# A change to a kernel

A Trainium2 kernel in Tile. Each change is traced through the code before it is run; then its result is given, and at the end why.

## The inputs

From the reference program:

~~~python
D_MODEL = 2048
BATCH = 1
SEQ = 256
DEPTH = 1
N_DIFF_HEADS = 8
DIFF_QK_DIM = 64
DIFF_V_DIM = 2 * DIFF_QK_DIM
N_DSA_HEADS = 8
DSA_HEAD_DIM = 128
N_IDX_HEADS = 16
IDX_DIM = 64
INDEX_TOPK = 256
D_FF = ((8 * D_MODEL // 3 + 255) // 256) * 256
ROPE_THETA = 500000.0
ROPE_FRACTION = 4
Q_BLOCK = 128
ADA_CHUNKS = 6
RMS_EPS = 1e-6
DIFF_Q = N_DIFF_HEADS * 2 * DIFF_QK_DIM
DIFF_K = N_DIFF_HEADS * 2 * DIFF_QK_DIM
DIFF_V = N_DIFF_HEADS * DIFF_V_DIM
DSA_Q = N_DSA_HEADS * DSA_HEAD_DIM
DSA_K = DSA_HEAD_DIM
DSA_V = DSA_HEAD_DIM
IDX_Q = N_IDX_HEADS * IDX_DIM
IDX_K = IDX_DIM
IDX_W = N_IDX_HEADS
PROJ_SIZES = (DIFF_Q, DIFF_K, DIFF_V, DSA_Q, DSA_K, DSA_V, IDX_Q, IDX_K, IDX_W)
PROJ_TOTAL = sum(PROJ_SIZES)
MIX_WIDTH = DIFF_V + N_DSA_HEADS * DSA_HEAD_DIM
kernel_name = "hybrid_diffattn_dsa_swiglu_adaln"
_drawn_inputs = setup_inputs
def setup_inputs(seed: int = 0) -> dict:
    key = jax.random.key(seed)
    ks = jax.random.split(key, 20)
    f32 = jnp.float32
    def nrm(k, shape, scale):
        return jax.random.normal(k, shape, f32) * scale
    def gain(k, shape):
        return 1.0 + 0.05 * jax.random.normal(k, shape, f32)
    x = jax.random.normal(ks[0], (BATCH, SEQ, D_MODEL), f32)
    c = jax.random.normal(ks[1], (BATCH, D_MODEL), f32)
    offset = jax.random.randint(ks[2], (BATCH, 1), 0, 1024, dtype=jnp.int32)
    positions = (jnp.arange(SEQ, dtype=jnp.int32)[None, :] + offset).astype(jnp.int32)
    return {
        "x": x,
        "c": c,
        "positions": positions,
        "w_ada": nrm(ks[3], (DEPTH, D_MODEL, ADA_CHUNKS * D_MODEL), 0.5 * D_MODEL ** -0.5),
        "b_ada": nrm(ks[4], (DEPTH, ADA_CHUNKS * D_MODEL), 0.02),
        "g_attn_pre": gain(ks[5], (DEPTH, D_MODEL)),
        "g_attn_post": gain(ks[6], (DEPTH, D_MODEL)),
        "g_ffn_pre": gain(ks[7], (DEPTH, D_MODEL)),
        "g_ffn_post": gain(ks[8], (DEPTH, D_MODEL)),
        "w_in": nrm(ks[9], (DEPTH, D_MODEL, PROJ_TOTAL), D_MODEL ** -0.5),
        "lambda_q1": nrm(ks[10], (DEPTH, DIFF_QK_DIM), 0.1),
        "lambda_k1": nrm(ks[11], (DEPTH, DIFF_QK_DIM), 0.1),
        "lambda_q2": nrm(ks[12], (DEPTH, DIFF_QK_DIM), 0.1),
        "lambda_k2": nrm(ks[13], (DEPTH, DIFF_QK_DIM), 0.1),
        "g_diff_sub": gain(ks[14], (DEPTH, DIFF_V_DIM)),
        "w_o": nrm(ks[15], (DEPTH, MIX_WIDTH, D_MODEL), MIX_WIDTH ** -0.5),
        "w_gate": nrm(ks[16], (DEPTH, D_MODEL, D_FF), D_MODEL ** -0.5),
        "w_up": nrm(ks[17], (DEPTH, D_MODEL, D_FF), D_MODEL ** -0.5),
        "w_down": nrm(ks[18], (DEPTH, D_FF, D_MODEL), D_FF ** -0.5),
    }
def setup_inputs(seed=0):
    import zlib
    import numpy as np
    out = dict(_drawn_inputs(seed))
    spreads = {}
    factors = {'g_attn_post': 3.584,
     'g_ffn_pre': 2.887,
     'g_ffn_post': 3.92,
     'lambda_q1': 8.0,
     'lambda_q2': 2.864,
     'g_diff_sub': 4.143}
    for name, (base, spread) in spreads.items():
        noise = np.random.default_rng([zlib.crc32(name.encode()), seed]).standard_normal(out[name].shape)
        drawn = base * np.exp(spread * noise) if base else spread * noise
        out[name] = __import__('jax').numpy.asarray(drawn.astype(out[name].dtype))
    for name, factor in factors.items():
        out[name] = (out[name] * factor).astype(out[name].dtype)
    return out
~~~

## The kernel

This version passes the check below.

~~~python
import math
from contextlib import ExitStack
import numpy as np
import concourse.bacc as _bacc
import concourse.bass as bass
import concourse.tile as tile
from concourse import mybir
from concourse.bass_utils import run_bass_kernel_spmd as _run
from concourse.masks import make_identity
from concourse._compat import with_exitstack
F32 = mybir.dt.float32
F32R = mybir.dt.float32r
I32 = mybir.dt.int32
BF16 = mybir.dt.bfloat16
AF = mybir.ActivationFunctionType
ALU = mybir.AluOpType
AX = mybir.AxisListType
PSUM = bass.MemoryType.PSUM
P = 128
S = 256
T = 2
D = 2048
KT = D // P
NPROJ = 5456
DFF = 5632
EPS = 1e-6
NEG = -(2.0 ** 100)
TOPK = min(256, S // 4)
C_DQ, C_DK, C_DV, C_SQ, C_SK, C_SV, C_IQ, C_IK, C_IW = (
    0, 1024, 2048, 3072, 4096, 4224, 4352, 5376, 5440)
LAM_INIT = 0.8 - 0.6 * math.exp(-0.3 * 0)
IDX_SCALE = (16 ** -0.5) * (64 ** -0.5)
INV_FREQ = [float(np.float32(500000.0 ** (-(2 * i) / 32.0))) for i in range(16)]
TWO_PI = 2.0 * math.pi
GROUPS = (1, 1, 2, 3, 4, 5)
GA_DVE = ()
F_DVE = ()
A_DVE = ()
RATE = (1, 2)
EARLY_F = False
ATT = 1
RAW = 5
WB = 3
AHEAD = 2
GF_EVERY = 2
NSPLIT = 2
CW1 = 6.28125
CW2 = 0.0019350051879882812
CW3 = TWO_PI - CW1 - CW2
@with_exitstack
def layer(ctx, tc, x, c, positions, w_ada, b_ada, g_attn_pre, g_attn_post, g_ffn_pre,
          g_ffn_post, w_in, lambda_q1, lambda_k1, lambda_q2, lambda_k2, g_diff_sub,
          w_o, w_gate, w_up, w_down, out):
    nc = tc.nc
    PE, DVE, ACT, POOL, SP = nc.tensor, nc.vector, nc.scalar, nc.gpsimd, nc.sync
    uid = [0]
    def nm(s):
        uid[0] += 1
        return f"{s}{uid[0]}"
    const = ctx.enter_context(tc.tile_pool(name="const", bufs=1))
    wp = ctx.enter_context(tc.tile_pool(name="wp", bufs=1))
    big = ctx.enter_context(tc.tile_pool(name="big", bufs=1))
    mmp = ctx.enter_context(tc.tile_pool(name="mmp", bufs=4, space=PSUM))
    trp = ctx.enter_context(tc.tile_pool(name="trp", bufs=3, space=PSUM))
    adp = ctx.enter_context(tc.tile_pool(name="adp", bufs=1, space=PSUM))
    def mm_bank():
        return mmp.tile([P, 512], F32, tag="mm", name=nm("mm"))
    def tr_bank():
        return trp.tile([P, 512], F32, tag="tr", name=nm("tr"))
    def ct(shape, name, dt=F32):
        return const.tile(shape, dt, tag=name, name=name)
    ident = ct([P, P], "ident")
    make_identity(nc, ident)
    ones = ct([P, P], "ones")
    POOL.memset(ones, 1.0)
    nhalf = ct([P, 8], "nhalf")
    POOL.memset(nhalf, -0.5)
    identb = ct([P, P], "identb", BF16)
    DVE.tensor_copy(identb, ident)
    M = ct([P, 384], "mask", BF16)
    POOL.memset(M, 0.0)
    for c0 in (0, 256):
        POOL.affine_select(out=M[:, c0:c0 + P], in_=M[:, c0:c0 + P], pattern=[[-1, P]],
                           compare_op=ALU.is_ge, fill=NEG, base=0, channel_multiplier=1)
    warm = ct([P, 1], "warm")
    ACT.activation(warm, nhalf[:, 0:1], AF.Silu)
    sel = ct([P, 2], "sel")
    for i in range(2):
        DVE.tensor_reduce(sel[:, i:i + 1], ident[:, i::32], axis=AX.X, op=ALU.add)
    b_rows = b_ada[0].rearrange("(r p) -> r p", p=P)
    R1 = ct([64, P], "rows1")
    SP.dma_start(R1[0:16], c[0].rearrange("(r p) -> r p", p=P))
    ACT.dma_start(R1[16:32], g_attn_pre[0].rearrange("(r p) -> r p", p=P))
    ACT.dma_start(R1[32:64], b_rows[0:32])
    xx = big.tile([P, 2, 4096], F32, tag="bigB", name="xx")
    xs = xx[:, 0, :].rearrange("p (t d) -> p t d", t=T)
    xT = xx[:, 1, :].rearrange("p (k q) -> p k q", k=KT)
    xd = x[0].rearrange("(t p) d -> p t d", p=P)
    for t in range(T):
        SP.dma_start(xs[:, t], xd[:, t])
    R2 = ct([49, P], "rows2")
    pos_i = ct([P, T], "pos_i", I32)
    def late_rows():
        SP.dma_start(R2[0:16], g_ffn_pre[0].rearrange("(r p) -> r p", p=P))
        SP.dma_start(R2[16:48], b_rows[48:80])
        SP.dma_start(R2[48:49], g_diff_sub[0:1])
        SP.dma_start(pos_i, positions[0].rearrange("(t p) -> p t", p=P))
    def to_cols(rows, n, name):
        tr = tr_bank()
        PE.transpose(tr[:, :n], rows, ident[:n, :n])
        o = ct([P, n], name)
        DVE.tensor_copy(o, tr[:, :n])
        return o
    cols = to_cols(R1, 64, "cols")
    gA, bA = cols[:, 16:32], cols[:, 32:64]
    csil = ct([P, KT], "csil")
    ACT.activation(csil, cols[:, 0:16], AF.Silu)
    c33 = ct([P, KT, 33], "c33")
    POOL.memset(c33, 0.0)
    DVE.tensor_copy(c33[:, :, 1], csil)
    def rstd(o, ss, n, width):
        t_ = const.tile([P, n], F32, tag=f"rs{n}", name=nm("rs"), bufs=2)
        DVE.tensor_scalar(t_, ss, 1.0 / width, EPS, op0=ALU.mult, op1=ALU.add)
        POOL.tensor_tensor(o, t_, nhalf[:, :n], op=ALU.pow)
    def wload(rows, k0, nk, c0, n):
        raw = wp.tile([P, 2048], F32, tag="raw", name=nm("raw"), bufs=RAW)
        rv = raw[:, :nk * n].rearrange("p (k n) -> p k n", n=n)
        SP.dma_start(rv, rows[k0 * P:(k0 + nk) * P, c0:c0 + n].rearrange("(k p) n -> p k n", p=P))
        parts = {}
        for a in range(0, nk, 2):
            m = min(2, nk - a)
            step = min(n, 1024 // m)
            for b in range(0, n, step):
                w = min(step, n - b)
                hi = wp.tile([P, 1024], F32R, tag="whi", name=nm("whi"), bufs=WB)
                lo = wp.tile([P, 1024], F32R, tag="wlo", name=nm("wlo"), bufs=WB)
                hv = hi[:, :m * w].rearrange("p (k n) -> p k n", n=w)
                lv = lo[:, :m * w].rearrange("p (k n) -> p k n", n=w)
                src = rv[:, a:a + m, b:b + w]
                ACT.activation(hv, src, AF.Copy)
                DVE.tensor_tensor(lv, src, hv.bitcast(F32), op=ALU.subtract)
                for i in range(m):
                    for q in range(0, w, 512):
                        e = min(q + 512, w)
                        parts[k0 + a + i, (b + q) // 512] = (hv[:, i, q:e], lv[:, i, q:e])
        return parts
    def mm3(ps, L, lk, t, whi, wlo, start, stop):
        hi, lo = L[:, 0, lk, t * P:(t + 1) * P], L[:, 1, lk, t * P:(t + 1) * P]
        PE.matmul(ps, lhsT=hi, rhs=whi, start=start, stop=False)
        PE.matmul(ps, lhsT=hi, rhs=wlo, start=False, stop=False)
        PE.matmul(ps, lhsT=lo, rhs=whi, start=False, stop=stop)
    ada_w = w_ada[0]
    modA = ct([P, 2, KT], "modA")
    modF = ct([P, 2, KT], "modF")
    units, loaded, used, after = [], [0], [0], []
    def ada_block(col0s, n, on_pe, finish, brow=None):
        st = {}
        kk = 2048 // n
        nu = KT // kk
        nb = len(col0s)
        def load(b, u):
            if u == 0 and (b == 0 or not on_pe):
                st["acc", b] = wp.tile([P, 512], F32, tag="aacc", name=nm("aacc"), bufs=2)
                if brow is not None:
                    if not on_pe:
                        POOL.memset(st["acc", b], 0.0)
                    SP.dma_start(st["acc", b][0:1], brow)
            raw = wp.tile([P, 2048], F32, tag="raw", name=nm("raw"), bufs=RAW)
            st[b, u] = raw.rearrange("p (k n) -> p k n", n=n)
            SP.dma_start(st[b, u], ada_w[u * kk * P:(u + 1) * kk * P, col0s[b]:col0s[b] + n]
                         .rearrange("(k p) n -> p k n", p=P))
        def use(b, u):
            if u == 0 and b == 0 and on_pe:
                st["ps"] = adp.tile([P, 512], F32, tag="ad", name=nm("ad"))
            for i in range(kk):
                k = u * kk + i
                w = st[b, u][:, i, :]
                if on_pe:
                    j = k % 4
                    extra = brow is not None and j == 0
                    PE.matmul(st["ps"][32 * j:32 * j + 32, :n], lhsT=c33[:, k, 1 - b:33 - b], rhs=w,
                              start=(b == 0 and k < 4), stop=(b == nb - 1 and k >= 12 and not extra),
                              tile_position=(0, 32 * j))
                    continue
                acc = st["acc", b][:, :n]
                if k == 0 and brow is None:
                    DVE.tensor_scalar(acc, w, csil[:, 0:1], None, op0=ALU.mult)
                else:
                    DVE.scalar_tensor_tensor(acc, w, csil[:, k:k + 1], acc, op0=ALU.mult, op1=ALU.add)
            if u == nu - 1 and b == nb - 1:
                if on_pe:
                    acc = st["acc", 0]
                    if brow is not None:
                        PE.matmul(st["ps"][0:32, :n], lhsT=ident[0:1, 0:32], rhs=acc[0:1, :n],
                                  start=False, stop=True, tile_position=(0, 0))
                    ACT.activation(acc[:, :n], st["ps"][:, :n], AF.Copy)
                    after.append(lambda: finish([acc]))
                else:
                    after.append(lambda: finish([st["acc", b] for b in range(nb)]))
        for b in range(nb):
            for u in range(nu):
                units.append((lambda b=b, u=u: load(b, u), lambda b=b, u=u: use(b, u)))
    def ada_loads():
        while loaded[0] < min(len(units), used[0] + AHEAD):
            units[loaded[0]][0]()
            loaded[0] += 1
    def ada_finish():
        while after:
            after.pop(0)()
    def ada_step(n=1):
        ada_finish()
        for _ in range(n):
            ada_loads()
            if used[0] < len(units):
                units[used[0]][1]()
                used[0] += 1
        ada_loads()
    def ada_until(n):
        if used[0] < n:
            ada_step(n - used[0])
        ada_finish()
    def ada_cols(dst, chunk, bcol, g, col, n, on_pe):
        m, k0 = n // P, col // P
        def finish(accs):
            ps = tr_bank()
            for i in range(m):
                if len(accs) == 1:
                    PE.matmul(ps[:, 2 * i:2 * i + 2], lhsT=accs[0][:, i * P:(i + 1) * P], rhs=sel,
                              start=True, stop=True)
                else:
                    for b in range(2):
                        PE.matmul(ps[:, 2 * i + b:2 * i + b + 1], lhsT=accs[b][:, i * P:(i + 1) * P],
                                  rhs=ones[:, 0:1], start=True, stop=True)
            d = dst[:, :, k0:k0 + m]
            DVE.tensor_tensor(d, ps[:, :2 * m].rearrange("p (m b) -> p b m", b=2),
                              bcol.rearrange("p (b k) -> p b k", b=2)[:, :, k0:k0 + m], op=ALU.add)
            DVE.scalar_tensor_tensor(d[:, 1], d[:, 1], 1.0, g[:, k0:k0 + m], op0=ALU.add, op1=ALU.mult)
        ada_block([chunk * D + col, (chunk + 1) * D + col], n, on_pe, finish)
    def ada_gate(G, chunk, col, on_pe):
        c0 = chunk * D + col
        def finish(accs):
            ps = tr_bank()
            PE.matmul(ps, lhsT=ones, rhs=accs[0], start=True, stop=True)
            DVE.tensor_tensor(G[:, col:col + 512], ps, G[:, col:col + 512], op=ALU.mult)
        ada_block([c0], 512, on_pe, finish, b_ada[0:1, c0:c0 + 512])
    ssx = ct([P, T], "ssx")
    rx = ct([P, T], "rx")
    for t in range(T):
        ACT.activation(xx[:, 1, 2048 * t:2048 * t + 2048], xs[:, t], AF.Square, accum_out=ssx[:, t:t + 1])
    rstd(rx, ssx, T, D)
    for t in range(T):
        DVE.tensor_scalar(xs[:, t], xs[:, t], rx[:, t:t + 1], None, op0=ALU.mult)
    for k0 in range(0, KT, 4):
        for t in range(T):
            tr = tr_bank()
            for i in range(4):
                PE.transpose(tr[:, i * P:(i + 1) * P], xs[:, t, (k0 + i) * P:(k0 + i + 1) * P], ident)
            ACT.activation(xT[:, k0:k0 + 4, t * P:(t + 1) * P],
                           tr.rearrange("p (k q) -> p k q", k=4), AF.Copy)
    def make_h(H, src, mod, k, qs=slice(0, S), lk=None, on_act=True):
        lk = k if lk is None else lk
        n = qs.stop - qs.start
        hf = wp.tile([P, S], F32, tag="hf", name=nm("hf"), bufs=2)
        hi, lo = H[:, 0, lk, qs], H[:, 1, lk, qs]
        if on_act:
            ACT.activation(hf[:, :n], src, AF.Identity, bias=mod[:, 0, k:k + 1], scale=mod[:, 1, k:k + 1])
            ACT.activation(hi, hf[:, :n], AF.Copy)
        else:
            ACT.activation(hi, src, AF.Identity, bias=mod[:, 0, k:k + 1], scale=mod[:, 1, k:k + 1])
            DVE.tensor_scalar(hf[:, :n], src, mod[:, 1, k:k + 1], mod[:, 0, k:k + 1],
                              op0=ALU.mult, op1=ALU.add)
        DVE.tensor_tensor(lo, hf[:, :n], hi.bitcast(F32), op=ALU.subtract)
    ph1 = ExitStack()
    pp = ph1.enter_context(tc.tile_pool(name="pp", bufs=1))
    PR = pp.tile([P, T, NPROJ], F32, tag="PR", name="PR")
    Hs = {}
    def group_h(gi, k0, nk):
        H = pp.tile([P, 2, max(GROUPS[gi % 2::2]), S], F32R, tag=f"h{gi % 2}", name=nm("h"))
        for k in range(nk):
            make_h(H, xT[:, k0 + k, :], modA, k0 + k, lk=k)
        Hs[gi] = H
    lam_t = ct([P, 2], "lam_t")
    nlam = ct([P, 1], "nlam")
    def rope(t, c0, heads, d):
        rot = d // 4
        f = rot // 2
        n = heads * rot
        xv = PR[:, t, c0:c0 + heads * d].rearrange("p (h d) -> p h d", d=d)[:, :, :rot] \
            .rearrange("p h (s f) -> p h s f", s=2)
        cst, snt = (cs8, sn8) if f == 8 else (cs, sn)
        m1 = pp.tile([P, P], F32, tag="rp1", name=nm("rp1"), bufs=1)
        m2 = pp.tile([P, P], F32, tag="rp2", name=nm("rp2"), bufs=1)
        v1 = m1[:, :n].rearrange("p (h s f) -> p h s f", s=2, f=f)
        v2 = m2[:, :n].rearrange("p (h s f) -> p h s f", s=2, f=f)
        DVE.tensor_tensor(v1, xv, cst[:, t, None, None, :].to_broadcast([P, heads, 2, f]), op=ALU.mult)
        for s in range(2):
            DVE.tensor_tensor(v2[:, :, s, :], xv[:, :, 1 - s, :],
                               snt[:, t, s, None, :].to_broadcast([P, heads, f]), op=ALU.mult)
        DVE.tensor_tensor(xv, v1, v2, op=ALU.add)
    score = pp.tile([P, 384], F32, tag="score", name="score")
    nsel = pp.tile([P, 384], F32, tag="nsel", name="nsel")
    nselb = pp.tile([P, 384], BF16, tag="nselb", name="nselb")
    iwS = pp.tile([P, T, 16], F32, tag="iwS", name="iwS")
    ikT = pp.tile([P, S], F32, tag="ikT", name="ikT")
    skT = pp.tile([P, S], F32, tag="skT", name="skT")
    SEG = (slice(0, 128), slice(128, 384))
    acc_started = [False]
    def idx_keys():
        ik2 = pp.tile([P, T, 2, 64], F32, tag="on", name="ik2", bufs=2)
        tr = tr_bank()
        for t in range(T):
            src = PR[:, t, C_IK:C_IK + 64]
            DVE.tensor_copy(ik2[:, t], src[:, None, :].to_broadcast([P, 2, 64]))
            DVE.tensor_scalar(iwS[:, t], PR[:, t, C_IW:C_IW + 16], IDX_SCALE, None, op0=ALU.mult)
            PE.transpose(tr[:, t * P:(t + 1) * P], ik2[:, t].rearrange("p a b -> p (a b)"), ident)
        DVE.tensor_copy(ikT, tr[:, :S])
    def to_T(dst_cols, copy_eng=None):
        tr = tr_bank()
        for i, (t, c0) in enumerate(dst_cols):
            PE.transpose(tr[:, i * P:(i + 1) * P], PR[:, t, c0:c0 + P], ident)
        n = len(dst_cols) * P
        o = pp.tile([P, 512], F32, tag="qT", name=nm("qT"), bufs=2)
        ACT.activation(o[:, :n], tr[:, :n], AF.Copy)
        return o
    def idx_pairs(p0):
        st = {}
        def s0():
            st["q"] = to_T([(0, C_IQ + p0 * P), (1, C_IQ + p0 * P),
                            (0, C_IQ + (p0 + 1) * P), (1, C_IQ + (p0 + 1) * P)])
        def pair(j):
            sc = [tr_bank() for _ in range(2)]
            for t in range(T):
                for i in range(2):
                    r = slice(64 * i, 64 * i + 64)
                    PE.matmul(sc[i][:, SEG[t]], lhsT=st["q"][r, (2 * j + t) * P:(2 * j + t + 1) * P],
                              rhs=ikT[r, :P * (t + 1)], start=True, stop=True)
            for i in range(2):
                rl = pp.tile([P, 384], F32, tag="pT", name=nm("rl"), bufs=2)
                ACT.activation(rl, sc[i][:, :384], AF.Relu)
                h = 2 * (p0 + j) + i
                for t in range(T):
                    w = iwS[:, t, h:h + 1]
                    if not acc_started[0]:
                        DVE.tensor_scalar(score[:, SEG[t]], rl[:, SEG[t]], w, None, op0=ALU.mult)
                    else:
                        DVE.scalar_tensor_tensor(score[:, SEG[t]], rl[:, SEG[t]], w,
                                                 score[:, SEG[t]], op0=ALU.mult, op1=ALU.add)
                acc_started[0] = True
        return [s0, lambda: pair(0), lambda: pair(1)]
    jobs, newjobs, active = [], [], []
    def attn_step(admit=1):
        for _ in range(admit):
            if jobs:
                active.append(jobs.pop(0))
        for j in list(active):
            j.pop(0)()
            if not j:
                active.remove(j)
    def top_k():
        m8 = pp.tile([P, T, 8], F32, tag="m8", name="m8")
        def head():
            tr = tr_bank()
            for t in range(T):
                PE.transpose(tr[:, t * P:(t + 1) * P], PR[:, t, C_SK:C_SK + P], ident)
            DVE.tensor_copy(skT, tr[:, :S])
            DVE.tensor_tensor(score, score, M, op=ALU.add)
        def rounds(r0):
            for r in range(r0, r0 + 2):
                for t in range(T):
                    src = (score if r == 0 else nsel)[:, SEG[t]]
                    DVE.max(m8[:, t], src)
                    DVE.match_replace(nsel[:, SEG[t]], m8[:, t], src, NEG)
        def tail():
            DVE.tensor_tensor(nsel, nsel, score, op=ALU.is_equal)
            DVE.tensor_scalar(nselb, nsel, NEG, None, op0=ALU.mult)
        return [head] + [lambda r=r: rounds(r) for r in range(0, TOPK // 8, 2)] + [tail]
    mixT = [None]
    mixed = set()
    def score_banks(mask, mms):
        sc = [tr_bank() for _ in range(2)]
        for i in range(2):
            PE.matmul(sc[i][:, :384], lhsT=identb, rhs=mask, start=True, stop=False)
        for t in range(T):
            for i in range(2):
                l, r = mms(i, t)
                PE.matmul(sc[i][:, SEG[t]], lhsT=l, rhs=r, start=False, stop=(t == T - 1))
        return sc
    def softmax_parts(sc, scale):
        s = pp.tile([P, 2, 384], F32, tag="sc", name=nm("s"), bufs=2)
        mx = pp.tile([P, 2, T], F32, tag="mx", name=nm("mx"), bufs=2)
        l = pp.tile([P, 2, T], F32, tag="l", name=nm("l"), bufs=2)
        for i in range(2):
            for t in range(T):
                DVE.tensor_reduce(mx[:, i, t:t + 1], sc[i][:, SEG[t]], axis=AX.X, op=ALU.max)
            DVE.tensor_scalar(mx[:, i], mx[:, i], -scale, None, op0=ALU.mult)
            for t in range(T):
                ACT.activation(s[:, i, SEG[t]], sc[i][:, SEG[t]], AF.Exp, bias=mx[:, i, t:t + 1],
                               scale=scale, accum_out=l[:, i, t:t + 1])
        return s, l
    def p_T(s2d):
        tr = tr_bank()
        for i in range(3):
            PE.transpose(tr[:, i * P:(i + 1) * P], s2d[:, i * P:(i + 1) * P], ident)
        o = pp.tile([P, 384], F32, tag="pT", name=nm("pT"), bufs=2)
        ACT.activation(o, tr[:, :384], AF.Copy)
        return o
    def dsa_pair(j):
        mt = mixT[0]
        c0 = C_SQ + 2 * j * P
        st = {}
        def s0():
            st["q"] = to_T([(0, c0), (1, c0), (0, c0 + P), (1, c0 + P)])
        def s1():
            qT = st["q"]
            sc = score_banks(nselb, lambda i, t: (qT[:, (2 * i + t) * P:(2 * i + t + 1) * P],
                                                  skT[:, :P * (t + 1)]))
            st["s"], st["l"] = softmax_parts(sc, 128 ** -0.5)
        def s2():
            s, l = st["s"], st["l"]
            DVE.reciprocal(l, l)
            for i in range(2):
                for t in range(T):
                    DVE.tensor_scalar(s[:, i, SEG[t]], s[:, i, SEG[t]], l[:, i, t:t + 1], None,
                                      op0=ALU.mult)
            st["p"] = [p_T(s[:, i]) for i in range(2)]
        def s3():
            o = tr_bank()
            v0, v1 = PR[:, 0, C_SV:C_SV + P], PR[:, 1, C_SV:C_SV + P]
            for i in range(2):
                pT, b = st["p"][i], 256 * i
                PE.matmul(o[:, b:b + P], lhsT=v0, rhs=pT[:, 0:128], start=True, stop=True)
                PE.matmul(o[:, b + P:b + 256], lhsT=v0, rhs=pT[:, 128:256], start=True, stop=False)
                PE.matmul(o[:, b + P:b + 256], lhsT=v1, rhs=pT[:, 256:384], start=False, stop=True)
            k = 8 + 2 * j
            ov = o.rearrange("p (k q) -> p k q", k=2)
            ACT.activation(mt[:, 0, k:k + 2, :], ov, AF.Copy)
            DVE.tensor_tensor(mt[:, 1, k:k + 2, :], ov, mt[:, 0, k:k + 2, :].bitcast(F32),
                              op=ALU.subtract)
            mixed.update((k, k + 1))
        return [s0, s1, s2, s3]
    def diff_head(h):
        mt = mixT[0]
        cq, ck, cv = C_DQ + h * P, C_DK + h * P, C_DV + h * P
        st = {}
        def s0():
            st["qk"] = to_T([(0, cq), (1, cq), (0, ck), (1, ck)])
        def s1():
            qk = st["qk"]
            sc = score_banks(M, lambda i, t: (qk[64 * i:64 * i + 64, t * P:(t + 1) * P],
                                              qk[64 * i:64 * i + 64, 256:256 + P * (t + 1)]))
            st["s"], st["l"] = softmax_parts(sc, 64 ** -0.5)
        def s2():
            s, l = st["s"], st["l"]
            rl = st["rl"] = pp.tile([P, 2, T], F32, tag="rcp", name=nm("rcp"), bufs=4)
            DVE.reciprocal(rl, l)
            w = pp.tile([P, T], F32, tag="w", name=nm("w"), bufs=2)
            DVE.scalar_tensor_tensor(w, l[:, 0, :], nlam, rl[:, 1, :], op0=ALU.mult, op1=ALU.mult)
            for t in range(T):
                DVE.scalar_tensor_tensor(s[:, 0, SEG[t]], s[:, 1, SEG[t]], w[:, t:t + 1],
                                         s[:, 0, SEG[t]], op0=ALU.mult, op1=ALU.add)
            st["a"] = p_T(s[:, 0])
        def s3():
            aT, rl = st["a"], st["rl"]
            v0, v1 = PR[:, 0, cv:cv + P], PR[:, 1, cv:cv + P]
            o = tr_bank()
            PE.matmul(o[:, 0:P], lhsT=aT[:, 0:128], rhs=v0, start=True, stop=True)
            PE.matmul(o[:, P:256], lhsT=aT[:, 128:256], rhs=v0, start=True, stop=False)
            PE.matmul(o[:, P:256], lhsT=aT[:, 256:384], rhs=v1, start=False, stop=True)
            on = st["on"] = pp.tile([P, T, P], F32, tag="on", name=nm("on"), bufs=2)
            ss = pp.tile([P, T], F32, tag="ss", name=nm("ss"), bufs=2)
            for t in range(T):
                ACT.activation(on[:, t], o[:, t * P:(t + 1) * P], AF.Square, scale=rl[:, 0, t:t + 1],
                               accum_out=ss[:, t:t + 1])
            rs = pp.tile([P, T], F32, tag="rsd", name=nm("rsd"), bufs=2)
            rstd(rs, ss, T, P)
            for t in range(T):
                DVE.tensor_scalar(on[:, t], o[:, t * P:(t + 1) * P], rl[:, 0, t:t + 1], rs[:, t:t + 1],
                                  op0=ALU.mult, op1=ALU.mult)
        def s4():
            tr = tr_bank()
            for t in range(T):
                PE.transpose(tr[:, t * P:(t + 1) * P], st["on"][:, t], ident)
            ACT.activation(mt[:, 0, h, :], tr[:, :S], AF.Copy, scale=g08)
            DVE.scalar_tensor_tensor(mt[:, 1, h, :], tr[:, :S], g08, mt[:, 0, h, :].bitcast(F32),
                                     op0=ALU.mult, op1=ALU.subtract)
            mixed.add(h)
        return [s0, s1, s2, s3, s4]
    Ga = big.tile([P, D], F32, tag="Ga", name="Ga")
    def attend(ci):
        c0 = ci * 512
        for t in range(T):
            if ci == 10:
                rope(t, C_IQ + 12 * 64, 5, 64)
            elif ci == 9:
                rope(t, C_IQ + 4 * 64, 8, 64)
            elif ci == 8:
                rope(t, C_IQ, 4, 64)
                rope(t, C_SK, 1, 128)
            elif ci in (6, 7):
                rope(t, c0, 4, 128)
            elif ci < 4:
                rope(t, c0, 8, 64)
        if ci == 10:
            idx_keys()
            newjobs.append(idx_pairs(6))
        elif ci == 9:
            newjobs.extend([idx_pairs(2), idx_pairs(4)])
        elif ci == 8:
            newjobs.extend([idx_pairs(0), top_k()])
        elif ci in (6, 7):
            newjobs.extend([dsa_pair(2 * (ci - 6) + j) for j in range(2)])
        elif ci in (2, 3):
            newjobs.extend([diff_head(4 * (ci - 2) + j) for j in range(4)])
    sizes = GROUPS
    need, k0 = [], 0
    for gi, nk in enumerate(sizes):
        k = k0
        while k < k0 + nk:
            w = next(w for w in (4, 2, 1) if w <= k0 + nk - k)
            ada_cols(modA, 0, bA, gA, k * P, w * P, gi not in A_DVE)
            k += w
        need.append(len(units))
        k0 += nk
    order = (0, 2, 4, 10, 9, 8, 1, 3, 5, 6, 7)
    while used[0] < need[0]:
        units[used[0]][0]()
        units[used[0]][1]()
        used[0] += 1
    loaded[0] = used[0]
    ada_finish()
    group_h(0, 0, sizes[0])
    late_rows()
    cols2 = to_cols(R2, 49, "cols2")
    gF, bF = cols2[:, 0:16], cols2[:, 16:48]
    g08 = ct([P, 1], "g08")
    DVE.tensor_scalar(g08, cols2[:, 48:49], 1.0 - LAM_INIT, None, op0=ALU.mult)
    invf = ct([P, 16], "invf")
    for i in range(16):
        POOL.memset(invf[:, i:i + 1], INV_FREQ[i])
    posf = ct([P, T], "posf")
    DVE.tensor_copy(posf, pos_i)
    ang = ct([P, T, 16], "ang")
    for t in range(T):
        DVE.tensor_scalar(ang[:, t], invf, posf[:, t:t + 1], None, op0=ALU.mult)
    turn_i = ct([P, T, 16], "turn_i", I32)
    turn = ct([P, T, 16], "turn")
    DVE.tensor_scalar(turn, ang, 1.0 / TWO_PI, None, op0=ALU.mult)
    DVE.tensor_copy(turn_i, turn)
    DVE.tensor_copy(turn, turn_i)
    for cw in (CW1, CW2, CW3):
        DVE.scalar_tensor_tensor(ang, turn, -cw, ang, op0=ALU.mult, op1=ALU.add)
    for sgn in (1.0, -1.0):
        DVE.tensor_scalar(turn, ang, sgn * math.pi, sgn * -TWO_PI,
                          op0=ALU.is_gt if sgn > 0 else ALU.is_lt, op1=ALU.mult)
        DVE.tensor_tensor(ang, ang, turn, op=ALU.add)
    DVE.tensor_scalar(ang, ang, 3.1415925, -3.1415925, op0=ALU.min, op1=ALU.max)
    sn = ct([P, T, 2, 16], "sn")
    cs = ct([P, T, 16], "cs")
    ACT.activation(sn[:, :, 1, :], ang, AF.Sin)
    ACT.activation(cs, ang, AF.Sin, scale=0.5)
    DVE.tensor_scalar(sn[:, :, 0, :], sn[:, :, 1, :], -1.0, None, op0=ALU.mult)
    DVE.tensor_tensor(cs, cs, cs, op=ALU.mult)
    DVE.tensor_scalar(cs, cs, -2.0, 1.0, op0=ALU.mult, op1=ALU.add)
    sn8 = ct([P, T, 2, 8], "sn8")
    cs8 = ct([P, T, 8], "cs8")
    DVE.tensor_copy(sn8.rearrange("p t s f -> p (t s) f"),
                    sn.rearrange("p t s f -> p (t s) f")[:, :, ::2])
    DVE.tensor_copy(cs8, cs[:, :, ::2])
    for b in range(4):
        ada_gate(Ga, 2, b * 512, b not in GA_DVE)
    need_ga = len(units)
    for b in range(4):
        ada_cols(modF, 3, bF, gF, b * 512, 512, b not in F_DVE)
        if b == 1:
            need_f1 = len(units)
    need_f2 = len(units)
    k0 = 0
    for gi, nk in enumerate(sizes):
        first, last = gi == 0, gi == len(sizes) - 1
        if last:
            mixT[0] = big.tile([P, 2, KT, S], F32R, tag="bigB", name="mixT")
            tc.keep_in_program_order(SP.dma_start(Ga, g_attn_post[0].partition_broadcast(P)))
        if gi == 2:
            lamv = ct([P, 4, 64], "lamv")
            for i, lv in enumerate((lambda_q1, lambda_k1, lambda_q2, lambda_k2)):
                tc.keep_in_program_order(SP.dma_start(lamv[:, i, :], lv[0].partition_broadcast(P)))
        if gi == 3:
            for i in range(2):
                DVE.tensor_tensor(lamv[:, 2 * i], lamv[:, 2 * i], lamv[:, 2 * i + 1], op=ALU.mult)
                DVE.tensor_reduce(lam_t[:, i:i + 1], lamv[:, 2 * i], axis=AX.X, op=ALU.add)
            ACT.activation(lam_t, lam_t, AF.Exp)
            DVE.scalar_tensor_tensor(nlam, lam_t[:, 1:2], -LAM_INIT, lam_t[:, 0:1],
                                     op0=ALU.add, op1=ALU.subtract)
        W = {1: 2048, 2: 1024}.get(nk, 512)
        spans = [(c, min(W, NPROJ - c)) for c in range(0, NPROJ, W)]
        if last:
            spans = [(512 * ci, min(512, NPROJ - 512 * ci)) for ci in order]
        blocks = [(si, a) for si in range(len(spans)) for a in range(k0, k0 + nk, 4)]
        ns = len(blocks)
        banks = {}
        for bi, (si, a) in enumerate(blocks):
            s0, sw = spans[si]
            tl = wload(w_in[0], a, min(4, k0 + nk - a), s0, sw)
            for b in range(0, sw, 512):
                c0, n = s0 + b, min(512, sw - b)
                if a == k0:
                    banks[c0] = [mm_bank() for _ in range(T)]
                for k in range(a, min(a + 4, k0 + nk)):
                    whi, wlo = tl[k, b // 512]
                    for t in range(T):
                        mm3(banks[c0][t][:, :n], Hs[gi], k - k0, t, whi, wlo, k == k0, k == k0 + nk - 1)
                if a + 4 < k0 + nk:
                    continue
                for t in range(T):
                    dst = PR[:, t, c0:c0 + n]
                    if first:
                        ACT.activation(dst, banks[c0][t][:, :n], AF.Copy)
                    else:
                        DVE.tensor_tensor(dst, banks[c0][t][:, :n], dst, op=ALU.add)
                if last:
                    attend(c0 // 512)
            if last:
                ada_step(RATE[bi % len(RATE)])
                for _ in range(ATT):
                    attn_step()
                jobs.extend(newjobs)
                newjobs.clear()
            else:
                lo_, hi_ = need[gi], need[gi + 1]
                goal = lo_ + -(-(hi_ - lo_) * (bi + 1) // max(1, ns - 2))
                if used[0] < min(goal, hi_):
                    ada_step(min(goal, hi_) - used[0])
                elif bi == ns - 2:
                    ada_until(hi_)
                    group_h(gi + 1, k0 + nk, sizes[gi + 1])
        k0 += nk
    mt = mixT[0]
    ssy = ct([P, T, 4], "ssy")
    ry = ct([P, T], "ry")
    def post(bank, t, ci, G, ss, dst, prev=None):
        cs_ = slice(ci * 512, ci * 512 + 512)
        src = bank
        if prev is not None:
            DVE.tensor_tensor(dst[:, t, cs_], bank, dst[:, t, cs_], op=ALU.add)
            src = dst[:, t, cs_]
        j = wp.tile([P, 512], F32, tag="aacc", name=nm("junk"), bufs=2)
        ACT.activation(j, src, AF.Square, accum_out=ss[:, t, ci:ci + 1])
        DVE.tensor_tensor(dst[:, t, cs_], src, G[:, cs_], op=ALU.mult)
    def tail_pair(rows, L, kbase, nk, cs, banks, side, done):
        blocks = [(a, ci) for a in range(0, nk - 4, 4) for ci in cs]
        for a, ci in blocks:
            for (k, _), (whi, wlo) in wload(rows, kbase + a, 4, ci * 512, 512).items():
                for t in range(T):
                    mm3(banks[ci, t], *L(k - kbase), t, whi, wlo, k == kbase, False)
            side()
        tl = {ci: wload(rows, kbase + nk - 4, 4, ci * 512, 512) for ci in cs}
        for t in range(T):
            for ci in cs:
                for (k, _), (whi, wlo) in tl[ci].items():
                    mm3(banks[ci, t], *L(k - kbase), t, whi, wlo, k == kbase, k == kbase + nk - 1)
            done(t)
    def side():
        ada_step()
        for _ in range(ATT):
            attn_step()
    def need_mix(ks):
        while not mixed.issuperset(ks):
            attn_step()
    banks = {(ci, t): mm_bank() for ci in (0, 1) for t in range(T)}
    for a in (0, 4, 8, 12):
        need_mix(range(a, a + 4))
        for ci in (0, 1):
            for (k, _), (whi, wlo) in wload(w_o[0], a, 4, ci * 512, 512).items():
                for t in range(T):
                    mm3(banks[ci, t], mt, k, t, whi, wlo, k == 0, k == KT - 1)
            side()
    while jobs or active:
        attn_step()
    ph1.close()
    ph2 = ctx.enter_context(tc.tile_pool(name="ph2", bufs=1))
    x1 = ph2.tile([P, T, D], F32, tag="x1", name="x1")
    for t in range(T):
        tc.keep_in_program_order(SP.dma_start(x1[:, t], xd[:, t]))
    y = ph2.tile([P, T, D], F32, tag="y", name="y")
    ada_until(need_ga)
    for ci in (0, 1):
        for t in range(T):
            post(banks[ci, t], t, ci, Ga, ssy, y)
    H2 = ph2.tile([P, 2, KT, S], F32R, tag="h2", name="h2")
    sst = ct([P, T], "sst")
    ss1 = ct([P, T, 2], "ss1")
    sss = ct([P, T], "sss")
    r1 = ct([P, T], "r1")
    dg = [ph2.tile([P, P], F32, tag=f"dg{t}", name=f"dg{t}") for t in range(T)]
    def h2_tiles(t, k0, k1):
        for k in range(k0, k1, 4):
            tr = tr_bank()
            for i in range(4):
                PE.matmul(tr[:, i * P:(i + 1) * P], lhsT=x1[:, t, (k + i) * P:(k + i + 1) * P],
                          rhs=dg[t], start=True, stop=True)
            for i in range(4):
                make_h(H2, tr[:, i * P:(i + 1) * P], modF, k + i, slice(t * P, (t + 1) * P),
                       on_act=i % 2 == 1)
    def residual(t):
        for ci in (2, 3):
            post(banks[ci, t], t, ci, Ga, ssy, y)
        DVE.tensor_reduce(sst[:, t:t + 1], ssy[:, t], axis=AX.X, op=ALU.add)
        rstd(ry[:, t:t + 1], sst[:, t:t + 1], 1, D)
        for h in range(2):
            hs = slice(1024 * h, 1024 * h + 1024)
            DVE.scalar_tensor_tensor(x1[:, t, hs], y[:, t, hs], ry[:, t:t + 1], x1[:, t, hs],
                                     op0=ALU.mult, op1=ALU.add)
            ACT.activation(y[:, t, hs], x1[:, t, hs], AF.Square, accum_out=ss1[:, t, h:h + 1])
        DVE.tensor_tensor(sss[:, t:t + 1], ss1[:, t, 0:1], ss1[:, t, 1:2], op=ALU.add)
        rstd(r1[:, t:t + 1], sss[:, t:t + 1], 1, D)
        DVE.tensor_scalar(dg[t], ident, r1[:, t:t + 1], None, op0=ALU.mult)
        if t == 0:
            ada_until(need_f1)
        h2_tiles(t, 0, 8)
    banks = {(ci, t): mm_bank() for ci in (2, 3) for t in range(T)}
    ada_until(need_f1) if EARLY_F else None
    tail_pair(w_o[0], lambda k: (mt, k), 0, KT, (2, 3), banks, side, residual)
    Gf = big.tile([P, D], F32, tag="Ga", name="Gf")
    tc.keep_in_program_order(SP.dma_start(Gf, g_ffn_post[0].partition_broadcast(P)))
    ssf = ct([P, T, 4], "ssf")
    NG = (4, 4, 3)
    fc = 0
    for gi, ng in enumerate(NG):
        gT = big.tile([P, 2, 16, S], F32R, tag="bigB", name=nm("gT"))
        def gslot(k):
            return gT, k
        parts = {}
        if gi == 0:
            part = ph2.tile([P, 4 * NSPLIT, 512], F32, tag="y", name="part")
            for lc in range(NSPLIT):
                for wi, w in enumerate((w_gate, w_up)):
                    banks = [mm_bank() for _ in range(T)]
                    for a in range(0, 8, 4):
                        tl = wload(w[0], a, 4, lc * 512, 512)
                        for t in range(T):
                            for (k, _), (whi, wlo) in tl.items():
                                mm3(banks[t], H2, k, t, whi, wlo, k == 0, k == 7)
                        if used[0] < need_f2:
                            ada_step(min(2, need_f2 - used[0]))
                    for t in range(T):
                        pt = parts[lc, wi, t] = part[:, 4 * lc + 2 * wi + t, :]
                        ACT.activation(pt, banks[t], AF.Copy)
            ada_until(need_f2)
            for t in range(T):
                h2_tiles(t, 8, 16)
            for b in range(4):
                ada_gate(Gf, 5, b * 512, False)
        for lc in range(ng):
            c0 = fc * 512
            sil = []
            for wi, w in enumerate((w_gate, w_up)):
                banks = [mm_bank() for _ in range(T)]
                first = 8 if (lc, wi, 0) in parts else 0
                for a in range(first, KT, 4):
                    for (k, _), (whi, wlo) in wload(w[0], a, 4, c0, 512).items():
                        for t in range(T):
                            mm3(banks[t], H2, k, t, whi, wlo, k == first, k == KT - 1)
                    if (lc > 0 or gi) and (a // 4) % GF_EVERY == 0:
                        ada_step()
                for t in range(T):
                    src = banks[t]
                    if first:
                        src = parts[lc, wi, t]
                        DVE.tensor_tensor(src, banks[t], src, op=ALU.add)
                    if wi == 0:
                        s_ = ph2.tile([P, 512], F32, tag="sil", name=nm("sil"), bufs=3)
                        ACT.activation(s_, src, AF.Silu)
                        sil.append(s_)
                    else:
                        DVE.tensor_tensor(sil[t], src, sil[t], op=ALU.mult)
                        tr = tr_bank()
                        for i in range(4):
                            PE.transpose(tr[:, i * P:(i + 1) * P], sil[t][:, i * P:(i + 1) * P], ident)
                        g, k = gslot(4 * lc)
                        qs = slice(t * P, (t + 1) * P)
                        tv = tr.rearrange("p (k q) -> p k q", k=4)
                        ACT.activation(g[:, 0, k:k + 4, qs], tv, AF.Copy)
                        DVE.tensor_tensor(g[:, 1, k:k + 4, qs], tv,
                                          g[:, 0, k:k + 4, qs].bitcast(F32), op=ALU.subtract)
            fc += 1
        if gi == 0:
            ff = ph2.tile([P, T, D], F32, tag="y", name="ff")
        def partial(bank, t, ci):
            dst = ff[:, t, ci * 512:ci * 512 + 512]
            if gi == 0:
                ACT.activation(dst, bank, AF.Copy)
            else:
                DVE.tensor_tensor(dst, bank, dst, op=ALU.add)
        kbase = (fc - ng) * 4
        nk = ng * 4
        last = gi == len(NG) - 1
        for ci in range(2 if last else 4):
            banks = [mm_bank() for _ in range(T)]
            for a in range(0, nk, 4):
                for (k, _), (whi, wlo) in wload(w_down[0], kbase + a, 4, ci * 512, 512).items():
                    g, gk = gslot(k - kbase)
                    for t in range(T):
                        mm3(banks[t], g, gk, t, whi, wlo, k == kbase, k == kbase + nk - 1)
            for t in range(T):
                if not last:
                    partial(banks[t], t, ci)
                else:
                    post(banks[t], t, ci, Gf, ssf, ff, prev=True)
    od = out[0].rearrange("(t p) d -> p t d", p=P)
    def finish_out(t):
        for ci in (2, 3):
            post(banks[ci, t], t, ci, Gf, ssf, ff, prev=True)
        DVE.tensor_reduce(sst[:, t:t + 1], ssf[:, t], axis=AX.X, op=ALU.add)
        rstd(ry[:, t:t + 1], sst[:, t:t + 1], 1, D)
        for ci in range(4):
            cs_ = slice(ci * 512, ci * 512 + 512)
            DVE.scalar_tensor_tensor(ff[:, t, cs_], ff[:, t, cs_], ry[:, t:t + 1], x1[:, t, cs_],
                                     op0=ALU.mult, op1=ALU.add)
            SP.dma_start(od[:, t, cs_], ff[:, t, cs_])
    banks = {(ci, t): mm_bank() for ci in (2, 3) for t in range(T)}
    tail_pair(w_down[0], gslot, kbase, nk, (2, 3), banks, lambda: None, finish_out)
NAMES = ("x", "c", "positions", "w_ada", "b_ada", "g_attn_pre", "g_attn_post", "g_ffn_pre",
         "g_ffn_post", "w_in", "lambda_q1", "lambda_k1", "lambda_q2", "lambda_k2",
         "g_diff_sub", "w_o", "w_gate", "w_up", "w_down")
def kernel(**inputs):
    arrays = {n: np.ascontiguousarray(inputs[n]) for n in NAMES}
    nc = _bacc.Bacc("TRN2", target_bir_lowering=False, num_devices=1)
    args = [nc.dram_tensor(f"in_{n}_dram", a.shape, mybir.dt.from_np(a.dtype),
                           kind="ExternalInput").ap() for n, a in arrays.items()]
    o = nc.dram_tensor("out_0_dram", (1, S, D), F32, kind="ExternalOutput").ap()
    with tile.TileContext(nc, schedule_with_timeline_sim=True) as tc:
        layer(tc, *args, o)
    r = _run(nc, [{f"in_{n}_dram": a for n, a in arrays.items()}], core_ids=[0])
    return r.results[0]["out_0_dram"]
~~~

## The check

Each version is built for the chip and then run in the instruction-level simulator with its race detector on. The run must end, and the outputs must be finite and agree with the reference within bounds. A version can fail by a data race, a semaphore race, a deadlock, NaN or inf, wrong values, a read of memory that it has not written, or a refusal by the build. The simulator fills memory that was never written with NaN and refuses most reads of bytes that still belong to an earlier tile. Tile gives a tile its slot at its first write; tiles of one tag take their slots in the order in which the code first writes them, while other ready work may be reordered; a deadlock over slots is found when the kernel is built. The race detector takes semaphore waits and drains, with what follows from them, as order. Queue order serves between TensorE's matmuls and transposes, except in the row-tile case below; on another engine it does not order a compute instruction's write after an earlier compute instruction's read, whatever the distance. It also counts as data races, when nothing orders them, two engines on one PSUM bank and 32-partition quadrant, reads included; two matmuls from different row tiles of one tiling mode into one bank and quadrant; and two Pool instructions in which different Q7 cores both read or both write the same 16 partitions, the cores being counted from each operand's start partition. A wait on an engine's compute instruction covers its earlier compute instructions. Most reads of SBUF or PSUM bytes last written under another tensor's name are refused, padding included.

## Change 1, to the kernel above

~~~diff
--- before.py
+++ after.py
@@ -32,18 +32,20 @@
 IDX_SCALE = (16 ** -0.5) * (64 ** -0.5)
 INV_FREQ = [float(np.float32(500000.0 ** (-(2 * i) / 32.0))) for i in range(16)]
 TWO_PI = 2.0 * math.pi
-GROUPS = (1, 1, 2, 3, 4, 5)
+GROUPS = (1, 1, 2, 4, 8)
 GA_DVE = ()
-F_DVE = ()
+F_DVE = (3,)
 A_DVE = ()
 RATE = (1, 2)
 EARLY_F = False
 ATT = 1
+ACCB = 2
+FRATE = 2
 RAW = 5
 WB = 3
 AHEAD = 2
-GF_EVERY = 2
-NSPLIT = 2
+GF_EVERY = 4
+NSPLIT = 3
 CW1 = 6.28125
 CW2 = 0.0019350051879882812
 CW3 = TWO_PI - CW1 - CW2
@@ -88,7 +90,7 @@
     for i in range(2):
         DVE.tensor_reduce(sel[:, i:i + 1], ident[:, i::32], axis=AX.X, op=ALU.add)
     b_rows = b_ada[0].rearrange("(r p) -> r p", p=P)
-    R1 = ct([64, P], "rows1")
+    R1 = wp.tile([64, P], F32, tag="hf", name="rows1", bufs=2)
     SP.dma_start(R1[0:16], c[0].rearrange("(r p) -> r p", p=P))
     ACT.dma_start(R1[16:32], g_attn_pre[0].rearrange("(r p) -> r p", p=P))
     ACT.dma_start(R1[32:64], b_rows[0:32])
@@ -98,7 +100,7 @@
     xd = x[0].rearrange("(t p) d -> p t d", p=P)
     for t in range(T):
         SP.dma_start(xs[:, t], xd[:, t])
-    R2 = ct([49, P], "rows2")
+    R2 = wp.tile([49, P], F32, tag="hf", name="rows2", bufs=2)
     pos_i = ct([P, T], "pos_i", I32)
     def late_rows():
         SP.dma_start(R2[0:16], g_ffn_pre[0].rearrange("(r p) -> r p", p=P))
@@ -160,11 +162,10 @@
         nb = len(col0s)
         def load(b, u):
             if u == 0 and (b == 0 or not on_pe):
-                st["acc", b] = wp.tile([P, 512], F32, tag="aacc", name=nm("aacc"), bufs=2)
+                st["acc", b] = wp.tile([P, 512], F32, tag="aacc", name=nm("aacc"), bufs=ACCB)
                 if brow is not None:
-                    if not on_pe:
-                        POOL.memset(st["acc", b], 0.0)
-                    SP.dma_start(st["acc", b][0:1], brow)
+                    st["row"] = wp.tile([1, 512], F32, tag="brow", name=nm("brow"), bufs=1)
+                    SP.dma_start(st["row"], brow)
             raw = wp.tile([P, 2048], F32, tag="raw", name=nm("raw"), bufs=RAW)
             st[b, u] = raw.rearrange("p (k n) -> p k n", n=n)
             SP.dma_start(st[b, u], ada_w[u * kk * P:(u + 1) * kk * P, col0s[b]:col0s[b] + n]
@@ -177,26 +178,23 @@
                 w = st[b, u][:, i, :]
                 if on_pe:
                     j = k % 4
-                    extra = brow is not None and j == 0
                     PE.matmul(st["ps"][32 * j:32 * j + 32, :n], lhsT=c33[:, k, 1 - b:33 - b], rhs=w,
-                              start=(b == 0 and k < 4), stop=(b == nb - 1 and k >= 12 and not extra),
+                              start=(b == 0 and k < 4), stop=(b == nb - 1 and k >= 12),
                               tile_position=(0, 32 * j))
                     continue
                 acc = st["acc", b][:, :n]
-                if k == 0 and brow is None:
+                if k == 0:
                     DVE.tensor_scalar(acc, w, csil[:, 0:1], None, op0=ALU.mult)
                 else:
                     DVE.scalar_tensor_tensor(acc, w, csil[:, k:k + 1], acc, op0=ALU.mult, op1=ALU.add)
             if u == nu - 1 and b == nb - 1:
                 if on_pe:
                     acc = st["acc", 0]
-                    if brow is not None:
-                        PE.matmul(st["ps"][0:32, :n], lhsT=ident[0:1, 0:32], rhs=acc[0:1, :n],
-                                  start=False, stop=True, tile_position=(0, 0))
                     ACT.activation(acc[:, :n], st["ps"][:, :n], AF.Copy)
-                    after.append(lambda: finish([acc]))
+                    accs = [acc]
                 else:
-                    after.append(lambda: finish([st["acc", b] for b in range(nb)]))
+                    accs = [st["acc", b] for b in range(nb)]
+                after.append(lambda: finish(accs, st.get("row")))
         for b in range(nb):
             for u in range(nu):
                 units.append((lambda b=b, u=u: load(b, u), lambda b=b, u=u: use(b, u)))
@@ -221,7 +219,7 @@
         ada_finish()
     def ada_cols(dst, chunk, bcol, g, col, n, on_pe):
         m, k0 = n // P, col // P
-        def finish(accs):
+        def finish(accs, row):
             ps = tr_bank()
             for i in range(m):
                 if len(accs) == 1:
@@ -238,9 +236,10 @@
         ada_block([chunk * D + col, (chunk + 1) * D + col], n, on_pe, finish)
     def ada_gate(G, chunk, col, on_pe):
         c0 = chunk * D + col
-        def finish(accs):
+        def finish(accs, row):
             ps = tr_bank()
-            PE.matmul(ps, lhsT=ones, rhs=accs[0], start=True, stop=True)
+            PE.matmul(ps, lhsT=ones, rhs=accs[0], start=True, stop=False)
+            PE.matmul(ps, lhsT=ones[0:1], rhs=row, start=False, stop=True)
             DVE.tensor_tensor(G[:, col:col + 512], ps, G[:, col:col + 512], op=ALU.mult)
         ada_block([c0], 512, on_pe, finish, b_ada[0:1, c0:c0 + 512])
     ssx = ct([P, T], "ssx")
@@ -581,7 +580,7 @@
             mixT[0] = big.tile([P, 2, KT, S], F32R, tag="bigB", name="mixT")
             tc.keep_in_program_order(SP.dma_start(Ga, g_attn_post[0].partition_broadcast(P)))
         if gi == 2:
-            lamv = ct([P, 4, 64], "lamv")
+            lamv = wp.tile([P, 4, 64], F32, tag="hf", name="lamv", bufs=2)
             for i, lv in enumerate((lambda_q1, lambda_k1, lambda_q2, lambda_k2)):
                 tc.keep_in_program_order(SP.dma_start(lamv[:, i, :], lv[0].partition_broadcast(P)))
         if gi == 3:
@@ -731,7 +730,8 @@
             return gT, k
         parts = {}
         if gi == 0:
-            part = ph2.tile([P, 4 * NSPLIT, 512], F32, tag="y", name="part")
+            part = [ph2.tile([P, 8, 512], F32, tag="y", name="part"),
+                    ph2.tile([P, 8, 512], F32, tag="part", name="part2") if NSPLIT > 2 else None]
             for lc in range(NSPLIT):
                 for wi, w in enumerate((w_gate, w_up)):
                     banks = [mm_bank() for _ in range(T)]
@@ -741,9 +741,9 @@
                             for (k, _), (whi, wlo) in tl.items():
                                 mm3(banks[t], H2, k, t, whi, wlo, k == 0, k == 7)
                         if used[0] < need_f2:
-                            ada_step(min(2, need_f2 - used[0]))
+                            ada_step(min(FRATE, need_f2 - used[0]))
                     for t in range(T):
-                        pt = parts[lc, wi, t] = part[:, 4 * lc + 2 * wi + t, :]
+                        pt = parts[lc, wi, t] = part[lc // 2][:, 4 * (lc % 2) + 2 * wi + t, :]
                         ACT.activation(pt, banks[t], AF.Copy)
             ada_until(need_f2)
             for t in range(T):
~~~

### Trace

1. The hunks in order.
- Constants: `GROUPS` (1,1,2,4,8) resizes `h0`/`h1` and moves the unit counts; `F_DVE = (3,)` puts `modF` block 3 on DVE; `ACCB` 2, `FRATE` 2, `GF_EVERY` 4, `NSPLIT` 3.
- `R1`, `R2`: from `const` to `wp`, tag `hf`, 2 slots.
- `load`: bias row goes to new tag `brow` ([1,512], 1 slot); Pool memset removed.
- `use`: bias matmul removed, `k == 0` always overwrites `acc`, `finish` takes `row`.
- `ada_cols.finish`: signature only.
- `ada_gate.finish`: second matmul, K=1, into the same `tr` bank.
- `lamv`: to tag `hf`.
- `part`: second tile `part2` [P,8,512], with new indexing.

2. Does SBUF hold? Bytes per partition, small tiles padded to 32.
- `wp`: raw 40960, whi and wlo 24576, aacc 4096, hf 2048, brow 2048; 73728.
- `big`: 32768 + 8192 = 40960.
- `const`: 8704 less 512 + 512 + 1024; 6656.
- `pp`: PR 43648, h0 2·8·256·4 = 16384, h1 8192, rp 1024, score/nsel/nselb 3840, iwS 128, ikT/skT 2048, on 2048, qT 4096, pT 3072, sc 6144, small tags 512; 91136.
- Phase 1 total: 212480.
- `ph2`: x1 16384, y 16384, h2 32768, dg 1024, sil 6144, part2 16384; 89088, total 210432.

The Trainium skill, "SBUF — State Buffer", gives about 208 KiB usable, 212992 bytes. The sum fits by 512 bytes, against a limit stated only approximately.

3. Unit counts. The `modA` blocks give 2, 2, 4, 8 and 8+8 units, so `need` = 2, 4, 8, 16, 32. Is `group_h` reached each time? For gi 0 and 1, ns = 3: goal met at bi 0, `group_h` at bi 1. For gi 2, ns = 6: bi 3 and bi 4. For gi 3, ns = 11: bi 8 and bi 9. So `used` = 32 on entry to the last group. `Ga` owns units 32–47; `modF` blocks own 48–55, 56–63, 64–71 and 72–79; `need_f1` = 64, `need_f2` = 80. H4 has 8 rows in `h0` and `k - k0` runs 0..7, in range.

4. Tag `hf`. First writes come in the order `R1`, the `hf` of group 0, `R2`, groups 1 and 2, `lamv`, the four `hf` of group 3. All 64 rows of `R1` and all 49 of `R2` are written by DMA before `to_cols` reads them. `lamv` holds one slot until the two DVE products and reductions, which need nothing but `lamv`; group 3 cycles through the other slot. No cycle forms here.

5. Removed memset and bias matmul. On DVE, `if k == 0: DVE.tensor_scalar(acc, w, ...)` writes all 128 partitions before any read. On PE, the four quadrants each start at `k < 4` and stop at `k >= 12`, and the ACT copy fills `acc`. `ones[0:1]` times `row` adds the bias once per output partition with `start=False`, onto columns just written with `start=True`. The values agree. The K=1 matmul follows a full-array matmul on the same bank, which is another tiling mode, so it is not the row-tile pair that the check counts.

6. Tag `brow`, one slot. After `use` of unit 34, `ada_loads` issues unit 36, whose row DMA is written before `finish` of block 0. That DMA takes its slot only after `PE.matmul(ps, lhsT=ones[0:1], rhs=row, ...)`. Nothing before that matmul reads the second row, and the raw loads carry another tag, so ready SP work may pass the DMA. This is a delay, provided the reordering happens.

7. Progress of `used`. The last group has 11 spans × 2 = 22 blocks; `RATE` alternates 1, 2, giving 33 steps and `used` = 65. The first `w_o` loop calls `side()` 4 × 2 = 8 times: 73. The eighth call runs `finish` of block 2, then unit 72, which first writes `st["acc", 0]` of block 3, tag `aacc`. The four `post` calls for ci 0, 1 each write `j = wp.tile([P, 512], F32, tag="aacc", ..., bufs=2)` through the second slot, one after another.

8. `tail_pair(w_o...)`: `range(0, 12, 4)` × 2 = 6 calls of `side()`, using units 73–78, so `used` = 79. Unit 76 is (b=1, u=0) and first writes `st["acc", 1]`. Both `aacc` slots are now held, and both stay held until `ada_cols.finish` reads `accs[b]` in its matmuls. That `finish` is queued only by unit 79, which has not been used. In `residual(0)`, `ada_until(need_f1)` sees 79 ≥ 64 and an empty `after` list, and does nothing.

9. Can `finish` run ahead of `residual`? Unit 79 was loaded before `residual(0)`, so its DVE work may be moved early. `finish` itself begins `ps = tr_bank()`. In the code, unit 79 is used in the first split block, `ada_step(min(2, 1))`, and `finish` runs at `ada_until(need_f2)`, after `h2_tiles(0, 0, 8)` and `h2_tiles(1, 0, 8)`. Tiles of tag `tr` are first written in code order, so its bank follows those four. The chain is:
- `finish` matmuls wait for the `tr` tiles of `h2_tiles`;
- those matmuls read `rhs=dg[t]`, made from `r1`, from the updated `x1`, from `ry`, from `sst`, from `ssy`;
- `ssy[:, 0, 2]` comes from `ACT.activation(j, src, AF.Square, accum_out=...)`;
- `j` needs an `aacc` slot, released only after the `finish` matmuls.

The chain closes on itself. In the earlier version block 3 ran on PE, where `acc` is first written by the final copy and one slot serves the block.

10. Remaining places. `part[lc // 2][:, 4 * (lc % 2) + 2 * wi + t, :]` gives rows 0–7 of `part` for lc 0, 1 and rows 0–3 of `part2` for lc 2; each row is written by ACT before its add. `fc` equals `lc` in group 0, so columns match, and 3 ≤ ng = 4. With `GF_EVERY` 4 only a = 0 steps: lc 3 gives 2, groups 1 and 2 give 8 and 6, total 16, exactly the `Gf` units 80–95. No later `ada_step` or `ada_finish` follows in the `w_down` loops, so `finish` of the last `Gf` block would never run, leaving columns 1536–2047 without the gate and giving wrong values in a run.

11. Weighing. The cycle of step 9 rests on counts fixed at trace time and on the write order of tags `aacc` and `tr`, so it holds on every schedule, and a slot deadlock is found at build, ahead of the wrong values of step 10. A refusal for space could come earlier only if the true limit lies below 212480 bytes; the sum says it fits. The forecast is a deadlock over the two `aacc` slots at the first `post` in `residual(0)`.

Verdict before the run: it deadlocks (chance of passing: 3 in 100).

### Result

The version deadlocked.

~~~text
DeadlockException: Deadlock detected!
Tile brow1206_6354 (needed by I-6355, InstDMACopy from kernel.py::168) is waiting for a slot of tag 'brow' of pool 'wp' (bufs=1); all of that tag's slots are held by brow1063_5473.
Tile Gf_4407 (needed by I-4408, InstDMACopy from kernel.py::723) is waiting for a slot of tag 'Ga' of pool 'big' (bufs=1); all of that tag's slots are held by Ga_186.
Tile junk849_4261 (needed by I-4262, InstActivation from kernel.py::646) is waiting for a slot of tag 'aacc' of pool 'wp' (bufs=2); all of that tag's slots are held by aacc780_3856, aacc814_4056.
Tile raw916_4635 (needed by I-4636, InstDMACopy from kernel.py::130) is waiting for a slot of tag 'raw' of pool 'wp' (bufs=5); all of that tag's slots are held by raw885_4453, raw892_4491, raw897_4525, raw904_4563, raw909_4597.
Tile whi888_4459 (needed by I-4461, InstActivation from kernel.py::142) is waiting for a slot of tag 'whi' of pool 'wp' (bufs=3); all of that tag's slots are held by whi881_4417, whi883_4421, whi886_4455.
If the tiles on a line above must be live at the same time, raise bufs= for their tag or give some of them another tag.
  line 831, in kernel: with tile.TileContext(nc, schedule_with_timeline_sim=True) as tc:
~~~

## Trying a fix

Step 9 names it: `junk849` waits on `aacc780` and `aacc814`, the two accumulators of the block that `F_DVE = (3,)` moved to DVE. `post` needs scratch outside `aacc`; the idle `sil` tag costs no space. Step 10's missing last `Gf` finish is mended too.

~~~diff
--- before.py
+++ after.py
@@ -643,5 +643,5 @@
             DVE.tensor_tensor(dst[:, t, cs_], bank, dst[:, t, cs_], op=ALU.add)
             src = dst[:, t, cs_]
-        j = wp.tile([P, 512], F32, tag="aacc", name=nm("junk"), bufs=2)
+        j = ph2.tile([P, 512], F32, tag="sil", name=nm("junk"), bufs=3)
         ACT.activation(j, src, AF.Square, accum_out=ss[:, t, ci:ci + 1])
         DVE.tensor_tensor(dst[:, t, cs_], src, G[:, cs_], op=ALU.mult)
@@ -795,4 +795,6 @@
         nk = ng * 4
         last = gi == len(NG) - 1
+        if last:
+            ada_until(len(units))
         for ci in range(2 if last else 4):
             banks = [mm_bank() for _ in range(T)]
~~~

Each junk tile has no reader and frees its `sil` slot after its own write, so `residual` no longer waits on block 3. Its finish then follows the `h2_tiles` banks. The `sil` slots were already counted, so no space is added. `ada_until(len(units))` runs the last `Gf` finish before the gate is read. The remaining risks are the single `brow` slot, the small space margin, and races or values that the deadlock kept from being run. Chance of passing: 85 in 100.

The patched version passed the check.

The run confirms that `junk` in tag `sil` ends the deadlock and that the whole check passes; the patched version was not run on a chip. The patch cures the fault and keeps every line of the change: it gives the scratch tile, whose line the change had left alone, another tag and pool, and adds a call of `ada_until`. It gives up the separation of `junk` from the three `sil` slots. No run left `ada_until(len(units))` out, so its need rests on the count in step 10.

## Why change 1 failed

A tile takes a slot that an earlier tile frees, so the instructions that free it must not depend on the new tile. The check states the rule for slots and for their order of first writes. Before the change, `F_DVE = ()` protected the `junk` line: on PE, block 3 first wrote its single accumulator in the final copy of unit 79, so a slot stayed open for `junk` in `residual(0)`.

On a chip. The build stops while the instructions are being ordered, so no program exists and nothing reaches a chip.

The trace in hindsight. Steps 7 to 9 decided it: the recount gives `need` 2, 4, 8, 16, 32 and `used` 65, 73, 79, and the message names the forecast tag with two accumulators as holders. The message does not name the closing link through tag `tr` in step 9; it rests on the code. The space sum of step 2 (212480 bytes) met no refusal. The single `brow` slot of step 6 and the K=1 matmul of step 5 stand unchanged in the patched version, which passed. The wrong values forecast in step 10 (2 + 8 + 6 = 16 steps) were never run, because the patched version adds the finish.

To carry over. When a change moves an accumulation to a path that writes its tiles earlier or uses more of them, count the step counter to each point where another tile of the same tag is first written. Check whether all `bufs` slots are held there, and whether the instruction that frees them depends on that tile.
